# A change to a kernel

A Trainium2 kernel in Tile. Each change is traced through the code before it is run; then its result is given, and at the end why.

## The inputs

From the reference program:

~~~python
D_MODEL = 1024
BATCH = 1
SEQ = 512
DEPTH = 1
GRID_W = 64
CTX_LEN = 256
EPS = 1e-6
MLA_HEADS = 8
MLA_NOPE = 64
MLA_ROPE = 32
MLA_V_HEAD = 64
MLA_Q_LORA = 384
MLA_KV_LORA = 256
MLA_WIDTH = MLA_HEADS * MLA_V_HEAD
MLA_SCALE = (MLA_NOPE + MLA_ROPE) ** -0.5
ROPE_AXIS_DIM = MLA_ROPE // 2
ROPE_THETA = 10000.0
Q_BLOCK = 128
GLA_HEADS = 4
GLA_HEAD_K = 128
GLA_HEAD_V = 128
GLA_KEY = GLA_HEADS * GLA_HEAD_K
GLA_VALUE = GLA_HEADS * GLA_HEAD_V
GLA_QSCALE = GLA_HEAD_K ** -0.5
GATE_RANK = 16
GATE_NORM = 16.0
GLA_CHUNK = 64
D_FF = 2816
CONV_W = 3
IN_SPLITS = (MLA_Q_LORA, MLA_KV_LORA, MLA_ROPE, GLA_KEY, GLA_KEY, GLA_VALUE, GLA_VALUE, 2 * GATE_RANK, 2 * D_MODEL)
IN_COLS = sum(IN_SPLITS)
kernel_name = "hybrid_mla_gla_convglu_dit"
_drawn_inputs = setup_inputs
def setup_inputs(seed: int = 0) -> dict:
    key = jax.random.key(seed)
    ks = jax.random.split(key, 24)
    f32 = jnp.float32
    def normal(k, shape, s=1.0):
        return s * jax.random.normal(k, shape, f32)
    def dense(k, shape, fan_in, gain=1.0):
        return normal(k, shape, gain * fan_in ** -0.5)
    def norm_gain(k, shape):
        return 1.0 + normal(k, shape, 0.05)
    return {
        "x": normal(ks[0], (BATCH, SEQ, D_MODEL)),
        "c": normal(ks[1], (BATCH, D_MODEL)),
        "ctx": normal(ks[2], (BATCH, CTX_LEN, D_MODEL)),
        "c_ctx": normal(ks[3], (D_MODEL,)),
        "w_ada": dense(ks[4], (DEPTH, D_MODEL, 6 * D_MODEL), D_MODEL, 0.5),
        "b_ada": normal(ks[5], (DEPTH, 6 * D_MODEL), 0.01),
        "norm1_g": norm_gain(ks[6], (DEPTH, D_MODEL)),
        "w_in": dense(ks[7], (DEPTH, D_MODEL, IN_COLS), D_MODEL),
        "q_norm_g": norm_gain(ks[8], (DEPTH, MLA_Q_LORA)),
        "w_uq": dense(ks[9], (DEPTH, MLA_Q_LORA, MLA_HEADS * (MLA_NOPE + MLA_ROPE)), MLA_Q_LORA),
        "kv_norm_g": norm_gain(ks[10], (DEPTH, MLA_KV_LORA)),
        "w_ukv": dense(ks[11], (DEPTH, MLA_KV_LORA, MLA_HEADS * (MLA_NOPE + MLA_V_HEAD)), MLA_KV_LORA),
        "gla_w_decay": dense(ks[12], (DEPTH, 2, GATE_RANK, GLA_KEY), GATE_RANK),
        "gla_b_decay": normal(ks[13], (DEPTH, 2, GLA_KEY), 0.1),
        "gla_norm_g": norm_gain(ks[14], (DEPTH, GLA_HEAD_V)),
        "w_br_mla": dense(ks[15], (DEPTH, MLA_WIDTH, D_MODEL), MLA_WIDTH),
        "w_br_gla": dense(ks[16], (DEPTH, GLA_VALUE, D_MODEL), GLA_VALUE),
        "w_out": dense(ks[17], (DEPTH, D_MODEL, D_MODEL), D_MODEL),
        "norm2_g": norm_gain(ks[18], (DEPTH, D_MODEL)),
        "w_up": dense(ks[19], (DEPTH, D_MODEL, 2 * D_FF), D_MODEL),
        "conv_w": dense(ks[20], (DEPTH, CONV_W, CONV_W, D_FF), CONV_W * CONV_W),
        "conv_b": normal(ks[21], (DEPTH, D_FF), 0.01),
        "w_down": dense(ks[22], (DEPTH, D_FF, D_MODEL), D_FF),
        "final_g": norm_gain(ks[23], (D_MODEL,)),
    }
def setup_inputs(seed=0):
    import zlib
    import numpy as np
    out = dict(_drawn_inputs(seed))
    spreads = {}
    factors = {'ctx': 3.775,
     'c_ctx': 3.183,
     'b_ada': 5.415,
     'norm1_g': 4.866,
     'q_norm_g': 8.0,
     'w_uq': 4.111,
     'kv_norm_g': 8.0,
     'gla_w_decay': 3.211,
     'gla_b_decay': 8.0,
     'gla_norm_g': 8.0,
     'norm2_g': 3.533,
     'conv_b': 43.178}
    for name, (base, spread) in spreads.items():
        noise = np.random.default_rng([zlib.crc32(name.encode()), seed]).standard_normal(out[name].shape)
        drawn = base * np.exp(spread * noise) if base else spread * noise
        out[name] = jnp.asarray(drawn.astype(out[name].dtype))
    for name, factor in factors.items():
        out[name] = (out[name] * factor).astype(out[name].dtype)
    return out
~~~

## The kernel

This version passes the check below. Parts that the changes do not touch are left out, as marked.

~~~python
from contextlib import ExitStack
import numpy as np
import concourse.bass as bass
import concourse.tile as tile
from concourse import mybir
from concourse._compat import with_exitstack
F32 = mybir.dt.float32
F32R = mybir.dt.float32r
I32 = mybir.dt.int32
AF = mybir.ActivationFunctionType
ALU = mybir.AluOpType
AX = mybir.AxisListType
T = 512
C = 256
D = 1024
KT = 8
NH = 8
GH = 4
FF = 2816
NF = FF // 128
EPS = 1e-6
ATT_SCALE = 96.0 ** -0.5
GQ_SCALE = 128.0 ** -0.5
CQ, CKV, CKR, CGQ, CGK, CGV, CGR, CLOW, CGA, CGB = (
    0, 384, 640, 672, 1184, 1696, 2208, 2720, 2752, 3776)
ROWS = [("c", 8), ("c_ctx", 8), ("norm1_g", 8), ("b_ada", 48), ("q_norm_g", 3), ("kv_norm_g", 2),
# ... lines 27 to 32 left out
NROWS = _r
NROW1 = ROW0["q_norm_g"]
# ... lines 35 to 37 left out
    ident = np.eye(128, dtype=np.float32)
# ... lines 39 to 58 left out
NCONST = 128 * 2 + 64 + 2
@with_exitstack
def block_kernel(ctx: ExitStack, tc: tile.TileContext, p, out):
    nc = tc.nc
    V, A, G, PE, SY = nc.vector, nc.scalar, nc.gpsimd, nc.tensor, nc.sync
    cnt = [0]
    def tl(pool, shape, dt, tag, bufs=None):
        cnt[0] += 1
        kw = {} if bufs is None else {"bufs": bufs}
        return pool.tile(shape, dt, name=f"{tag}_{cnt[0]}", tag=tag, **kw)
    cpool = ctx.enter_context(tc.tile_pool(name="cpool", bufs=1))
    small = ctx.enter_context(tc.tile_pool(name="small", bufs=2))
    s4 = ctx.enter_context(tc.tile_pool(name="s4", bufs=30))
    st = ctx.enter_context(tc.tile_pool(name="st", bufs=4))
    psp = ctx.enter_context(tc.tile_pool(name="psp", bufs=4, space=bass.MemoryType.PSUM))
    A.preload_act_table_set("natural_log_exp_and_others")
    def pb():
        return tl(psp, [128, 512], F32, "pb", 4)
    def p2():
        return tl(psp, [128, 1024], F32, "p2", 2)
    def S4(shape, dt=F32R):
        return tl(s4, shape, dt, "s4")
    def S4f():
        return S4([128, 1024], F32)
    def sm(n, tag, bufs=2):
        return tl(small, [128, n], F32, tag, bufs)
    def raw_tile():
        return tl(st, [128, 1024], F32, "raw", 3)
    def whl():
        return tl(st, [128, 1024], F32R, "whi", 4), tl(st, [128, 1024], F32R, "wlo", 4)
    def f(ap):
        return ap.bitcast(F32)
    def tt(eng, out_, a, b, op):
        eng.tensor_tensor(out=out_, in0=a, in1=b, op=op)
    def sub(eng, out_, a, b):
        eng.tensor_tensor(out=out_, in0=a, in1=b, op=ALU.subtract)
    def split(hi, lo, src, eng=None):
        A.copy(hi, src)
        sub(eng or G, lo, src, f(hi))
    def mm3(o, sh, sl, mh, ml, first, last):
        PE.matmul(o, lhsT=sh, rhs=mh, start=first, stop=False)
        PE.matmul(o, lhsT=sh, rhs=ml, start=False, stop=False)
        PE.matmul(o, lhsT=sl, rhs=mh, start=False, stop=last)
    def mm(o, a, b, first=True, last=True):
        PE.matmul(o, lhsT=a, rhs=b, start=first, stop=last)
    def k3(t_, k, n):
        return t_[:, 0:k * n].rearrange("p (k n) -> p k n", k=k)
    def grp(ap, a):
        return ap.rearrange("p (a b) -> p a b", a=a)
    def rep(ap, a):
        return ap.rearrange("p (a b) -> p a b", a=1).broadcast_to([ap.shape[0], a, ap.shape[1]])
    def each(ap, n):
        return ap.rearrange("p (a b) -> p a b", b=1).broadcast_to([ap.shape[0], ap.shape[1], n])
    def rstd(ss, n, inv_n):
        v, r, t = sm(n, f"rv{n}"), sm(n, f"rr{n}"), sm(n, f"rt{n}")
        V.tensor_scalar(out=v, in0=ss, scalar1=inv_n, scalar2=EPS, op0=ALU.mult, op1=ALU.add)
        V.tensor_scalar(out=r.bitcast(I32), in0=v.bitcast(I32), scalar1=-0.5, scalar2=1597463007.0,
                        op0=ALU.mult, op1=ALU.add)
        V.tensor_scalar(out=v, in0=v, scalar1=-0.5, scalar2=None, op0=ALU.mult)
        for _ in range(3):
# ... lines 119 to 128 left out
        V.tensor_scalar(out=v, in0=ss, scalar1=-0.5 * inv_n, scalar2=-0.5 * EPS, op0=ALU.mult, op1=ALU.add)
        A.activation(r, v, AF.Ln, scale=-2.0)
        A.activation(r, r, AF.Exp, scale=-0.5)
# ... lines 132 to 139 left out
    def view(name):
        return p[name][0].rearrange("(k p) n -> p k n", p=128)
# ... lines 142 to 144 left out
    def load_cols(w, c0, n=128, k0=0, k1=KT):
        r = raw_tile()
        SY.dma_start(out=k3(r, k1 - k0, n), in_=w[:, k0:k1, c0:c0 + n])
        return r
    def split_w(r, n=1024, eng=None):
        h, l = whl()
        split(h[:, 0:n], l[:, 0:n], r[:, 0:n], eng)
        return h, l
    cst = tl(cpool, [128, NCONST], F32, "cst")
    pcol = tl(cpool, [128, 128], F32, "pcol")
    cwT = tl(cpool, [128, 198], F32, "cwT")
    ident = cst[:, 0:128]
# ... lines 157 to 166 left out
    def cols(name, j, n):
        return pcol[:, ROW0[name] + j:ROW0[name] + j + n]
    def col(name, j):
        return cols(name, j, 1)
    def mod_rows(o, piece):
        for rnd in range(2):
            for g in range(4):
                kt = 2 * g + rnd
                PE.matmul(o[32 * g:32 * g + 32, :], lhsT=cstat[:, kt, :], rhs=piece[:, kt, :],
                          start=(rnd == 0), stop=(rnd == 1))
    def mod_part(c0, acc, tile_):
        for k0 in (0, 4):
            r3 = k3(tile_(), 4, 256)
            SY.dma_start(out=r3, in_=w_ada[:, k0:k0 + 4, c0:c0 + 256])
            for k in range(4):
                c_ = cstat[:, k0 + k, 0:1]
                if k0 + k == 0:
                    V.tensor_scalar(out=acc, in0=r3[:, k, :], scalar1=c_, scalar2=None, op0=ALU.mult)
                else:
                    V.scalar_tensor_tensor(out=acc, in0=r3[:, k, :], scalar=c_, in1=acc, op0=ALU.mult, op1=ALU.add)
        return acc
    def mod_small(acc, dst, add_cols, mul_cols):
        ps = pb()
        for i in range(2):
            mm(ps[:, i:i + 1], acc[:, i * 128:(i + 1) * 128], ones[:, 0:1])
        tt(V, dst, ps[:, 0:2], add_cols, ALU.add)
        if mul_cols is not None:
            tt(V, dst, dst, mul_cols, ALU.mult)
    def mod_bcast(acc, dst):
        ps = pb()
        mm(ps[:, 0:256], ones, acc)
        tt(V, dst, dst, ps[:, 0:256], ALU.add)
    hTh = [S4([128, 2, 512]) for _ in range(4)]
    hTl = [S4([128, 2, 512]) for _ in range(4)]
    cTh = [S4([128, 4, 256]) for _ in range(2)]
    cTl = [S4([128, 4, 256]) for _ in range(2)]
    def lat(kt, a=0, n=512):
        return hTh[kt // 2][:, kt % 2, a:a + n], hTl[kt // 2][:, kt % 2, a:a + n]
    def cxt(kt, a=0, n=256):
        return cTh[kt // 4][:, kt % 4, a:a + n], cTl[kt // 4][:, kt % 4, a:a + n]
    def tok(kt, t):
        return lat(kt, t * 128, 128) if t < 4 else cxt(kt, (t - 4) * 128, 128)
    def proj(w, ps, tokens=lat, n=512):
        wh, wl = k3(w[0], 8, 128), k3(w[1], 8, 128)
        for k in range(KT):
            h_, l_ = tokens(k)
            mm3(ps[:, 0:n], wh[:, k, :], wl[:, k, :], h_, l_, k == 0, k == 7)
    LF = S4([128, 1024])
    lfs = LF[:, 0:768]
    WD = S4([128, 1024])
    wst, smask = WD[:, 0:512], f(WD)[:, 512:1024]
    oT = [None] * 4
    with tc.tile_pool(name="e1", bufs=1) as e1:
        def EK(n=768, dt=F32):
            return tl(e1, [128, n], dt, "kT", 4)
        def EP():
            return tl(e1, [128, 768], F32, "P", 4)
        qtab = tl(e1, [128, 512], F32, "qtab")
        X0 = tl(e1, [128, 512], F32, "X", 1)
        pk, pk2, pw = X0[:, 0:128], X0[:, 128:256], grp(X0[:, 256:512], 2)
        ktab = tl(e1, [128, 512], F32, "pl", 2)
        V.memset(cstat, 0.0)
        G.memset(f(WD), 0.0)
        def load_rows(eng, name, k):
            src = p[name]
            if name == "c_ctx":
                src = src.rearrange("(a b) -> a b", b=128)
            elif name == "gla_b_decay":
                src = src[0].rearrange("x (a b) -> (x a) b", b=128)
            else:
                src = src.rearrange("x (a b) -> (x a) b", b=128)
            r0 = ROW0[name]
            eng.dma_start(out=pk[r0:r0 + k, :] if r0 < NROW1 else pk2[r0 - NROW1:r0 - NROW1 + k, :], in_=src)
        def load_ada(j):
            a_, b_ = S4([128, 8, 128], F32), S4([128, 8, 128], F32)
            SY.dma_start(out=a_, in_=w_ada[:, :, j * 128:j * 128 + 128])
            SY.dma_start(out=b_, in_=w_ada[:, :, 1024 + j * 128:1024 + j * 128 + 128])
            return a_, b_
        kvw = [[S4([128, 4, 256]) for _ in range(2)] for _ in range(2)]
        def load_w(j):
            r = raw_tile()
            SY.dma_start(out=r[:, 0:640], in_=w_in[:, j, CQ:CQ + 640])
            split(kvw[j // 4][0][:, j % 4, :], kvw[j // 4][1][:, j % 4, :], r[:, 384:640])
            return split_w(r, 384)
        def load_x(t):
            x_t = S4([128, 1024], F32)
            src = p["x"][0, t * 128:(t + 1) * 128, :] if t < 4 else p["ctx"][0, (t - 4) * 128:(t - 3) * 128, :]
            SY.dma_start(out=x_t, in_=src)
            return x_t
        for i_, (name, k) in enumerate(ROWS):
            load_rows((A if i_ < 4 else G), name, k)
        SY.dma_start(out=cst, in_=p["consts"][:, 0:NCONST])
        xs = [load_x(t) for t in range(4)]
        junk = tl(e1, [128, 1024], mybir.dt.bfloat16, "ph", 2)
        def normalise(t0, n):
            ss = sm(n, f"ssx{n}")
            for t in range(n):
                A.activation(junk, xs[t0 + t], AF.Square, accum_out=ss[:, t:t + 1])
            r_ = rstd_exp(ss, n, 1.0 / D)
            for t in range(n):
                V.tensor_scalar(out=xs[t0 + t], in0=xs[t0 + t], scalar1=r_[:, t:t + 1], scalar2=None, op0=ALU.mult)
        ps0 = pb()
        PE.transpose(ps0[:, 0:NROW1], pk[0:NROW1, :], ident[0:NROW1, 0:NROW1])
        V.tensor_copy(pcol[:, 0:NROW1], ps0[:, 0:NROW1])
        cc = pcol[:, 0:16]
        se, sc_ = sm(16, "se", 1), sm(16, "sc_", 1)
        A.activation(se, cc, AF.Exp, scale=-1.0)
        V.tensor_scalar(out=se, in0=se, scalar1=1.0, scalar2=None, op0=ALU.add)
# ... lines 275 to 277 left out
        for dst, j in ((b1sc, 8), (b2sc, 32)):
            V.tensor_scalar(out=dst, in0=pcol[:, ROW0["b_ada"] + j:ROW0["b_ada"] + j + 8], scalar1=1.0, scalar2=None,
                            op0=ALU.add)
        shc, scc = tl(small, [128, 8, 2], F32, "shc", 1), tl(small, [128, 8, 2], F32, "scc", 1)
        def modulation(j, ada):
            mp = pb()
            mod_rows(mp[:, 0:128], ada[0])
            mod_rows(mp[:, 128:256], ada[1])
            rows = EP()[:, 0:256]
            V.tensor_copy(rows, mp[:, 0:256])
            mm(mp[:, 256:258], rows[:, 0:128], sel)
            mm(mp[:, 258:260], rows[:, 128:256], sel)
            V.tensor_scalar(out=shc[:, j, :], in0=mp[:, 256:258], scalar1=col("b_ada", j), scalar2=None, op0=ALU.add)
            V.tensor_scalar(out=scc[:, j, :], in0=mp[:, 258:260], scalar1=b1sc[:, j:j + 1], scalar2=col("norm1_g", j),
                            op0=ALU.add, op1=ALU.mult)
        def modulated(j, ctx_):
            n = 2 if ctx_ else 4
            tp = pb()
            for t in range(n):
                PE.transpose(tp[:, t * 128:(t + 1) * 128], xs[4 * ctx_ + t][:, j * 128:(j + 1) * 128], ident)
            ht = EP()
            A.activation(ht[:, 0:128 * n], tp[:, 0:128 * n], AF.Identity, scale=scc[:, j, ctx_:ctx_ + 1],
                         bias=shc[:, j, ctx_:ctx_ + 1])
            h_, l_ = cxt(j) if ctx_ else lat(j)
            V.tensor_copy(h_, ht[:, 0:128 * n])
            sub(G if ctx_ else V, l_, ht[:, 0:128 * n], f(h_))
        def load_misc():
            r = raw_tile()
            r3 = k3(r, 8, 64)
            SY.dma_start(out=r3[:, :, 0:32], in_=w_in[:, :, CKR:CKR + 32])
            SY.dma_start(out=r3[:, :, 32:64], in_=w_in[:, :, CLOW:CLOW + 32])
            mh, ml_ = S4([128, 8, 128]), S4([128, 8, 128])
            src = k3(raw_tile(), 8, 128)
            V.tensor_copy(src[:, :, 0:32], r3[:, :, 0:32])
            sw_o = src[:, :, 32:64].rearrange("p k (a s d) -> p k a s d", a=2, s=2)
            sw_i = r3[:, :, 0:32].rearrange("p k (a s d) -> p k a s d", a=2, s=2)
            lo_o = src[:, :, 64:128].rearrange("p k (x u d) -> p k x u d", x=2, u=2)
            lo_i = r3[:, :, 32:64].rearrange("p k (x d) -> p k x d", x=2)
            for s in range(2):
                V.tensor_copy(sw_o[:, :, :, s, :], sw_i[:, :, :, 1 - s, :])
                V.tensor_copy(lo_o[:, :, :, s, :], lo_i)
            split(mh, ml_, src, V)
            return mh, ml_
        ada = {0: load_ada(0)}
        wj = {0: load_w(0)}
        ada[1] = load_ada(1)
        normalise(0, 2)
        normalise(2, 2)
        modulation(0, ada[0])
        modulated(0, 0)
        accK, accQ, accR = p2(), p2(), pb()
        kb_ = [accK[:, 0:512], accK[:, 512:1024]]
        qb_ = [accQ[:, 0:512], accQ[:, 512:1024], accR]
        modulation(1, ada[1])
        def kv_w(j, k):
            return [kvw[j // 4][i][:, j % 4, k * 128:(k + 1) * 128] for i in range(2)]
        for j in range(8):
            if j + 2 < 8:
                ada[j + 2] = load_ada(j + 2)
            if j + 1 < 8:
                wj[j + 1] = load_w(j + 1)
                modulated(j + 1, 0)
            if j + 2 < 8:
                modulation(j + 2, ada[j + 2])
            if j == 5:
                G.dma_start(out=pw[:, 0, :], in_=p["conv_w"][0].rearrange("a b (c d) -> (a b c) d", d=128)[0:128])
                G.dma_start(out=pw[0:70, 1, :], in_=p["conv_w"][0].rearrange("a b (c d) -> (a b c) d", d=128)[128:198])
                G.dma_start(out=qtab, in_=p["consts"][:, NCONST:NCONST + 512])
                G.dma_start(out=ktab[0:64, :], in_=p["consts"][0:64, NCONST + 512:NCONST + 1024])
                xs += [load_x(4), load_x(5)]
                mwh, mwl = load_misc()
            h_, l_ = lat(j)
            for k in range(2):
                mm3(kb_[k], *kv_w(j, k), h_, l_, j == 0, j == 7)
            for k in range(3):
                ws = slice(k * 128, (k + 1) * 128)
                mm3(qb_[k], wj[j][0][:, ws], wj[j][1][:, ws], h_, l_, j == 0, j == 7)
        def spread(ps, r_, n):
            for t in range(n):
                mm(ps[:, t * 128:(t + 1) * 128], r_[:, t:t + 1].broadcast_to([128, 128]), ident)
        def squares(banks, n):
            sq = [EP() for _ in banks]
            for s_, b_ in zip(sq, banks):
                A.activation(s_[:, 0:128 * n], b_, AF.Square)
            return sq
        def factors(sq, n, width):
            ss = pb()
            for t in range(n):
                for k, s_ in enumerate(sq):
                    mm(ss[:, t:t + 1], s_[:, t * 128:(t + 1) * 128], ones[:, 0:1], k == 0, k == len(sq) - 1)
            return rstd_exp(ss[:, 0:n], n, 1.0 / width)
        kvLh, kvLl, kvC = S4([128, 2, 512]), S4([128, 2, 512]), S4([128, 4, 256])
        def kvl(k, t=None):
            if t is None:
                return (kvLh[:, k, :], kvLl[:, k, :]), (kvC[:, k, :], kvC[:, 2 + k, :])
            if t < 4:
                return kvLh[:, k, t * 128:(t + 1) * 128], kvLl[:, k, t * 128:(t + 1) * 128]
            a = (t - 4) * 128
            return kvC[:, k, a:a + 128], kvC[:, 2 + k, a:a + 128]
        def kv_norm(banks, rk, n, i):
            rp = pb()
            spread(rp, rk, n)
            rb = EP()
            A.copy(rb[:, 0:128 * n], rp[:, 0:128 * n])
            for k in range(2):
                kn = EP()
                V.scalar_tensor_tensor(out=kn[:, 0:128 * n], in0=banks[k], scalar=col("kv_norm_g", k),
                                       in1=rb[:, 0:128 * n], op0=ALU.mult, op1=ALU.mult)
                split(*kvl(k)[i], kn[:, 0:128 * n], V)
        mps = [None, None]
        def misc(i):
            mps[i] = pb()
            tokens, n = ((lat, 512), (cxt, 256))[i]
            for k in range(KT):
                h_, l_ = tokens(k)
                mm3(mps[i][:, 0:n], mwh[:, k, :], mwl[:, k, :], h_, l_, k == 0, k == 7)
            for d in range(2):
                src = mps[i][64 + 32 * d:96 + 32 * d, 0:n]
                hi = lfs[64 * d:64 * d + 32, 512 * i:512 * i + n]
                A.copy(hi, src)
                sub(V, lfs[64 * d + 32:64 * d + 64, 512 * i:512 * i + n], src, f(hi))
        sqk = squares(kb_, 4)
        normalise(4, 2)
        ps1 = pb()
        n2 = NROWS - NROW1
        PE.transpose(ps1[:, 0:n2], pk2[0:n2, :], ident[0:n2, 0:n2])
        V.tensor_copy(pcol[:, NROW1:NROWS], ps1[:, 0:n2])
        misc(0)
        rk = factors(sqk, 4, 256)
        qA, qB, qC = S4([128, 2, 512]), S4([128, 2, 512]), S4([128, 2, 512])
        qch = [qA[:, 0, :], qA[:, 1, :], qC[:, 0, :]]
        qcl = [qB[:, 0, :], qB[:, 1, :], qC[:, 1, :]]
        for k in range(3):
            g_ = col("q_norm_g", k)
            A.activation(qch[k], qb_[k], AF.Copy, scale=g_)
            V.scalar_tensor_tensor(out=qcl[k], in0=qb_[k], scalar=g_, in1=f(qch[k]), op0=ALU.mult, op1=ALU.subtract)
        for j in range(2):
            modulated(j, 1)
        kv_norm(kb_, rk, 4, 0)
        for j in range(2, 8):
            modulated(j, 1)
        sqq = squares(qb_, 4)
        accC = pb()
        cb_ = [accC[:, 0:256], accC[:, 256:512]]
        for j in range(8):
            h_, l_ = cxt(j)
            mm3(cb_[0], *kv_w(j, 0), h_, l_, j == 0, False)
            mm3(cb_[1], *kv_w(j, 1), h_, l_, False, j == 7)
        rq = factors(sqq, 4, 384)
        misc(1)
        rkc = factors(squares(cb_, 2), 2, 256)
        rbq = pb()
        spread(rbq, rq, 4)
        tt(V, qtab, qtab, rbq, ALU.mult)
        rot, rot2 = EP(), EP()
        tt(V, rot[0:32, 0:512], mps[0][0:32, :], ktab[0:32, :], ALU.mult)
        tt(V, rot2[0:32, 0:512], mps[0][32:64, :], ktab[32:64, :], ALU.mult)
        tt(V, rot[0:32, 0:512], rot[0:32, 0:512], rot2[0:32, 0:512], ALU.add)
        A.copy(rot[0:32, 512:768], mps[1][0:32, 0:256])
        Vh = [S4([128, 2, 512]) for _ in range(3)]
        Vl = [S4([128, 2, 512]) for _ in range(3)]
        wvh, wvl = whl()
        wkh, wkl = whl()
        for k in range(2):
            r = raw_tile()
            SY.dma_start(out=r, in_=w_ukv[:, k, :])
            r4 = r.rearrange("p (h s d) -> p h s d", h=8, s=2)
            for s, (h_, l_) in ((1, (wvh, wvl)), (0, (wkh, wkl))):
                hv, lv = grp(h_[:, k * 512:(k + 1) * 512], 8), grp(l_[:, k * 512:(k + 1) * 512], 8)
                A.copy(hv, r4[:, :, s, :])
                sub(G, lv, r4[:, :, s, :], f(hv))
        def values(t):
            ps = pb()
            for k in range(2):
                sh, sl = kvl(k, t)
                mm3(ps, sh, sl, wvh[:, k * 512:(k + 1) * 512], wvl[:, k * 512:(k + 1) * 512], k == 0, k == 1)
            A.copy(Vh[t // 2][:, t % 2, :], ps)
            sub(V, Vl[t // 2][:, t % 2, :], ps, f(Vh[t // 2][:, t % 2, :]))
        for t in range(2):
            values(t)
        kv_norm(cb_, rkc, 2, 1)
        kTh, kTl = [EK(768, F32R), EK(768, F32R)], [EK(768, F32R), EK(768, F32R)]
        for i in range(2):
            for a in (64, 96):
                A.copy(kTh[i][a:a + 32, :], rot[0:32, :])
                if i == 0:
                    sub(V, kTl[i][a:a + 32, :], rot[0:32, :], f(kTh[0][a:a + 32, :]))
                else:
                    V.tensor_copy(kTl[i][a:a + 32, :], kTl[0][a:a + 32, :])
        for t in range(2, 6):
            values(t)
        r = raw_tile()
        for d in range(2):
            G.dma_start(out=r[64 * d:64 * d + 16, 0:512], in_=p["gla_w_decay"][0, d])
        wd2 = S4([128, 2, 512])
        for d in range(2):
            rw = slice(64 * d, 64 * d + 16)
            split(wd2[rw, 0, :], wd2[rw, 1, :], r[rw, 0:512], V)
            for n in range(3):
                G.dma_start(out=wst[64 * d + 16 * n:64 * d + 16 * n + 16, :], in_=wd2[rw, n % 2, :])
        tp = pb()
        PE.transpose(tp[:, 0:128], pw[:, 0, :], ident)
        PE.transpose(tp[:, 128:198], pw[0:70, 1, :], ident[0:70, 0:70])
        V.tensor_copy(cwT, tp[:, 0:198])
        wqh, wql = [], []
        for k in range(3):
            r = raw_tile()
            SY.dma_start(out=r[:, 0:768], in_=w_uq[:, k, :])
            r3 = grp(r[:, 0:768], 8)
            h_, l_ = whl()
            h3, l3 = grp(h_, 8), grp(l_, 8)
            A.copy(h3[:, :, 0:96], r3)
            sub(G, l3[:, :, 0:96], r3, f(h3[:, :, 0:96]))
            for z in (h3, l3):
                src = f(z)[:, :, 64:96].rearrange("p h (a s d) -> p h a s d", a=2, s=2)
                dst = z[:, :, 96:128].rearrange("p h (a s d) -> p h a s d", a=2, s=2)
                for s in range(2):
                    V.tensor_copy(dst[:, :, :, s, :], src[:, :, :, 1 - s, :])
            wqh.append(h3)
            wql.append(l3)
        kps = [None]
        def prep_q(h):
            qp = pb()
            for k in range(3):
                mm3(qp, wqh[k][:, h, :], wql[k][:, h, :], qch[k], qcl[k], k == 0, k == 2)
            X = tl(e1, [128, 512], F32, "X", 1)
            tt(V, X, qp, qtab, ALU.mult)
            q2 = S4([128, 2, 512])
            split(q2[:, 0, :], q2[:, 1, :], X)
            return q2
        def prep_k(h):
            i, pr = h % 2, h // 2
            if i == 0:
                kp = p2()
                for (a, b, n) in ((0, 512, 0), (512, 768, 1)):
                    for k in range(2):
                        ws = slice(k * 512 + pr * 128, k * 512 + (pr + 1) * 128)
                        mh, ml = kvl(k)[n]
                        mm3(kp[:, a:b], wkh[:, ws], wkl[:, ws], mh, ml, k == 0, k == 1)
                kps[0] = kp
            A.copy(kTh[i][0:64, :], kps[0][64 * i:64 * i + 64, 0:768])
            sub(V, kTl[i][0:64, :], kps[0][64 * i:64 * i + 64, 0:768], f(kTh[i][0:64, :]))
        def softmax(h, q2):
            i = h % 2
            P = []
            for n in range(4):
                cs = slice(n * 128, (n + 1) * 128)
                sp = p2()
                for (a, b) in ((0, 512), (512, 768)):
                    mm3(sp[:, a:b], q2[:, 0, cs], q2[:, 1, cs], kTh[i][:, a:b], kTl[i][:, a:b], True, True)
                mx, rs = sm(1, "mx", 4), sm(1, "rs", 4)
                V.tensor_reduce(out=mx, in_=sp[:, 0:768], op=ALU.max, axis=AX.X, negate=True)
                pt = EP()
                A.activation(pt, sp[:, 0:768], AF.Exp, bias=mx, accum_out=rs)
                V.reciprocal(rs, rs)
# ... lines 533 to 535 left out
        def attend(h, P):
            i, pr = h % 2, h // 2
            po = pb()
            vs = slice(pr * 128, (pr + 1) * 128)
            for half in range(2):
                for kk in range(3):
                    tp = pb()
                    for m in range(2):
                        for n in range(2):
                            PE.transpose(tp[:, m * 256 + n * 128:m * 256 + (n + 1) * 128],
                                         P[2 * half + n][:, (2 * kk + m) * 128:(2 * kk + m + 1) * 128], ident)
                    ph, pl = tl(e1, [128, 512], F32R, "ph", 2), tl(e1, [128, 512], F32R, "pl", 2)
                    A.copy(ph, tp)
                    sub(V, pl, tp, f(ph))
                    for m in range(2):
                        kt = 2 * kk + m
                        mm3(po[:, half * 256:(half + 1) * 256], Vh[kk][:, m, vs], Vl[kk][:, m, vs],
                            ph[:, m * 256:(m + 1) * 256], pl[:, m * 256:(m + 1) * 256], kt == 0, kt == 5)
            if i == 0:
                oT[pr] = S4([128, 2, 512])
            rw = slice(64 * i, 64 * i + 64)
            A.copy(oT[pr][rw, 0, :], po[rw, :])
            sub(V, oT[pr][rw, 1, :], po[rw, :], f(oT[pr][rw, 0, :]))
        q2 = prep_q(0)
        prep_k(0)
        for h in range(NH):
            P = softmax(h, q2)
# ... lines 563 to 565 left out
            attend(h, P)
    glav = [S4([128, 2, 512], F32) for _ in range(3)]
    for half in range(2):
        wv = []
        for k0 in (0, 4):
            r = raw_tile()
            SY.dma_start(out=k3(r, 4, 256), in_=w_in[:, k0:k0 + 4, CGV + half * 256:CGV + half * 256 + 256])
            h_, l_ = split_w(r)
            for k in range(4):
                wv.append((k3(h_, 4, 256)[:, k, :], k3(l_, 4, 256)[:, k, :]))
        for t in range(6):
            ps = pb()
            for k in range(KT):
                sh, sl = tok(k, t)
                mm3(ps[:, 0:256], sh, sl, wv[k][0], wv[k][1], k == 0, k == 7)
            A.copy(glav[t // 2][:, t % 2, half * 256:half * 256 + 256], ps[:, 0:256])
    yT = [None] * GH
    m1 = [None] * 4
    gt1 = S4([128, 1024], F32)
    G.dma_start(out=gt1, in_=p["b_ada"][0:1, 2048:3072].broadcast_to([128, 1024]))
    with tc.tile_pool(name="egl", bufs=1) as eg:
# ... lines 587 to 589 left out
        def E2(tag, n, bufs):
            return tl(eg, [128, 2, n], F32, tag, bufs)
        def w2():
            return tl(eg, [128, 512], F32, "w2", 2)
        def proj_kq(h):
            wk = split_w(load_cols(w_in, CGK + h * 128))
            kp = p2()
            proj(wk, kp)
            proj(wk, kp[:, 512:768], cxt, 256)
            gk = tl(eg, [128, 768], F32, "gk", 1)
            A.copy(gk, kp[:, 0:768])
            wq = split_w(load_cols(w_in, CGQ + h * 128))
            qp = pb()
# ... lines 603 to 606 left out
        def decay(h):
            zp, zc = p2(), [pb(), pb()]
            T1, T2, C1, C2 = E2("T1", 512, 2), E2("T2", 512, 2), E2("C1", 256, 1), E2("C2", 256, 1)
            for d in range(2):
                rw = slice(64 * d, 64 * d + 64)
                wd = wst[rw, h * 128:(h + 1) * 128]
                mm(zp[:, d * 512:(d + 1) * 512], wd, lfs[rw, 0:512])
                mm(zc[d][:, 0:256], wd, lfs[rw, 512:768])
# ... lines 615 to 642 left out
        def g8(t_):
            return t_.rearrange("p d (a b) -> p (d a) b", a=4)
        def apply(kq, dec):
            gk, gq = kq
            T1, T2, C1, C2, ml = dec
            Qp, Qi = S4([128, 2, 512], F32), S4([128, 2, 512], F32)
            tt(G, C1, rep(gk[:, 512:768], 2), C1, ALU.mult)
            tt(V, Qp, rep(gq, 2), T1, ALU.mult)
            tt(V, T2, rep(gk[:, 0:512], 2), T2, ALU.mult)
            tt(V, g8(T1), g8(T2), each(ml[:, 2, :], 128), ALU.mult)
            tt(V, g8(Qi), g8(Qp), each(ml[:, 0, :], 128), ALU.mult)
            return Qp, Qi
        ORDER = ([0, 1, 2, 3], [3, 2, 1, 0])
        def vh(h, t):
            return glav[t // 2][:, t % 2, h * 128:(h + 1) * 128]
        def states(h, dec):
            T1, T2, C1, C2, ml = dec
            tp, tc_ = p2(), pb()
            for d in range(2):
                for t in range(2):
                    PE.transpose(tc_[:, d * 256 + t * 128:d * 256 + (t + 1) * 128], C1[:, d, t * 128:(t + 1) * 128], ident)
            V.tensor_copy(C2, grp(tc_, 2))
            for d in range(2):
                for t in ORDER[d][:3]:
                    PE.transpose(tp[:, d * 512 + t * 128:d * 512 + (t + 1) * 128], T1[:, d, t * 128:(t + 1) * 128], ident)
            A.copy(T1[:, 0, 0:384], tp[:, 0:384])
            A.copy(T1[:, 1, 128:512], tp[:, 640:1024])
            up = p2()
            St = tl(eg, [128, 2, 4, 128], F32, "S", 1)
# ... lines 672 to 677 left out
            for d in range(2):
                A.copy(St[:, d, ORDER[d][0], :], up[:, d * 512:d * 512 + 128])
            for n in range(3):
                for d in range(2):
# ... lines 682 to 686 left out
        def output(h, dec, Q, St):
            K = dec[1]
# ... lines 689 to 691 left out
            for t in range(4):
                c0, c1 = slice(t * 128, t * 128 + 64), slice(t * 128 + 64, t * 128 + 128)
                cs = slice(t * 128, t * 128 + 128)
                mm(xp[:, c0], K[:, 1, cs], Qp[:, 1, c0])
                mm(xp[0:64, c1], K[:, 0, c0], Qp[:, 0, c1])
                mm(xp[64:128, c1], K[:, 1, c1], Qp[:, 1, c1])
                ys = slice(t * 64, t * 64 + 64)
                mm(yp[0:64, ys], K[:, 0, c0], Qp[:, 0, c0])
                mm(yp[64:128, ys], K[:, 0, c1], Qp[:, 0, c1])
            Am = w2()
            tt(V, grp(Am, 4), grp(xp, 4), rep(twice_diag, 4), ALU.mult)
            for hf in range(2):
                rw = slice(64 * hf, 64 * hf + 64)
                V.copy_predicated(grp(Am, 4)[rw, :, rw], below.bitcast(I32).rearrange("p (a b) -> p a b", a=1)[rw]
                                  .broadcast_to([64, 4, 64]), grp(yp[rw, :], 4))
            op = pb()
            for t in range(4):
                cs = slice(t * 128, (t + 1) * 128)
                mm(op[:, cs], Qi[:, 0, cs], St[:, 0, t, :], True, False)
                mm(op[:, cs], Qi[:, 1, cs], St[:, 1, t, :], False, False)
                mm(op[:, cs], Am[:, cs], vh(h, t), False, True)
            on = w2()
            A.activation(on, op, AF.Square)
# ... lines 715 to 719 left out
        def sigmoid(dst, ps):
            A.activation(dst, ps, AF.Exp, scale=-1.0)
            A.activation(dst, dst, AF.Ln, bias=1.0)
            A.activation(dst, dst, AF.Exp, scale=-1.0)
        def gate_out(h, on):
# ... lines 725 to 731 left out
            for t in range(4):
                cs = slice(t * 128, (t + 1) * 128)
                PE.transpose(tp[:, cs], on[:, cs], ident)
            V.scalar_tensor_tensor(out=gr, in0=tp, scalar=col("gla_norm_g", 0), in1=gr, op0=ALU.mult, op1=ALU.mult)
            yT[h] = S4([128, 2, 512])
            split(yT[h][:, 0, :], yT[h][:, 1, :], gr, V)
        def merge_mla(j):
            wga = split_w(load_cols(w_in, CGA + j * 128))
# ... lines 740 to 743 left out
            wbm = split_w(load_cols(w_brm, j * 128, k1=4), 512)
            bm = pb()
            for k in range(4):
                mm3(bm, k3(wbm[0], 4, 128)[:, k, :], k3(wbm[1], 4, 128)[:, k, :], oT[k][:, 0, :], oT[k][:, 1, :], k == 0,
                    k == 3)
            if j % 2 == 0:
                m1[j // 2] = S4([128, 2, 512], F32)
            tt(V, m1[j // 2][:, j % 2, :], bm, sg, ALU.mult)
        dec = decay(0)
        kq = proj_kq(0)
        Q = apply(kq, dec)
        for h in range(GH):
            St = states(h, dec)
            on = output(h, dec, Q, St)
            if h + 1 < GH:
                ndec = decay(h + 1)
                kq = proj_kq(h + 1)
            gate_out(h, on)
            if h + 1 < GH:
                dec = ndec
                Q = apply(kq, dec)
            part = mod_part(2048 + h * 256, tl(eg, [128, 256], F32, "mp", 1), S4f)
            for j in (2 * h, 2 * h + 1):
                merge_mla(j)
            mod_bcast(part, gt1[:, h * 256:(h + 1) * 256])
    emf = ctx.enter_context(tc.tile_pool(name="emf", bufs=1))
    x2 = [tl(emf, [128, 1024], F32, f"x2{t}") for t in range(4)]
    for t in range(4):
        SY.dma_start(out=x2[t], in_=p["x"][0, t * 128:(t + 1) * 128, :])
    mg = [None] * 8
    wo = []
    def load_wo(k):
        r = raw_tile()
        SY.dma_start(out=r, in_=w_out[:, k, :])
        h_, l_ = S4([128, 1024]), S4([128, 1024])
        split(h_, l_, r, V if k in (5, 7) else G)
        wo.append((h_, l_))
    with tc.tile_pool(name="emg", bufs=1) as em_:
        for j in range(8):
            part = mod_part(3072 + j * 256, tl(em_, [128, 256], F32, "mp", 2), raw_tile)
            wgb = split_w(load_cols(w_in, CGB + j * 128))
            gb = pb()
            proj(wgb, gb)
            wbg = split_w(load_cols(w_brg, j * 128, k1=4), 512)
            bg = pb()
            for k in range(4):
                mm3(bg, k3(wbg[0], 4, 128)[:, k, :], k3(wbg[1], 4, 128)[:, k, :], yT[k][:, 0, :], yT[k][:, 1, :], k == 0,
                    k == 3)
            sg = tl(em_, [128, 512], F32, "sg", 2)
            A.activation(sg, gb, AF.Sigmoid)
            tt(V, sg, bg, sg, ALU.mult)
            tt(V, sg, sg, m1[j // 2][:, j % 2, :], ALU.add)
            mg[j] = S4([128, 2, 512])
            split(mg[j][:, 0, :], mg[j][:, 1, :], sg, V)
            if j in (2, 4, 5, 6):
                load_wo(len(wo))
            if j < 4:
                mod_small(part, modsh2[:, 2 * j:2 * j + 2], cols("b_ada", 24 + 2 * j, 2), None)
            else:
                j2 = 2 * j - 8
                mod_small(part, modsc2[:, j2:j2 + 2], b2sc[:, j2:j2 + 2], cols("norm2_g", j2, 2))
        for k in range(4, 8):
            load_wo(k)
        h2h = [S4([128, 2, 512]) for _ in range(4)]
        h2l = [S4([128, 2, 512]) for _ in range(4)]
        for t in range(4):
            cs = slice(t * 128, (t + 1) * 128)
            mp = p2()
            for k in range(8):
                for half in range(2):
                    hs = slice(half * 512, (half + 1) * 512)
                    mm3(mp[:, hs], mg[k][:, 0, cs], mg[k][:, 1, cs], wo[k][0][:, hs], wo[k][1][:, hs], k == 0, k == 7)
            xn = tl(em_, [128, 1024], F32, "xn", 2)
            for half in range(2):
                hs = slice(half * 512, (half + 1) * 512)
                tt(V, xn[:, hs], mp[:, hs], gt1[:, hs], ALU.mult)
                tt(V, x2[t][:, hs], x2[t][:, hs], xn[:, hs], ALU.add)
            s2 = sm(1, "s2")
            A.activation(xn, x2[t], AF.Square, accum_out=s2)
            r2 = rstd(s2, 1, 1.0 / D)
            V.tensor_scalar(out=xn, in0=x2[t], scalar1=r2, scalar2=None, op0=ALU.mult)
            for kk in range(2):
                tp = pb()
                for k in range(4):
                    PE.transpose(tp[:, k * 128:(k + 1) * 128], xn[:, (4 * kk + k) * 128:(4 * kk + k + 1) * 128], ident)
                ht = tl(em_, [128, 4, 128], F32, "ht2", 2)
                for k in range(4):
                    kt = 4 * kk + k
                    V.tensor_scalar(out=ht[:, k, :], in0=tp[:, k * 128:(k + 1) * 128], scalar1=modsc2[:, kt:kt + 1],
                                    scalar2=modsh2[:, kt:kt + 1], op0=ALU.mult, op1=ALU.add)
                for k in range(2):
                    split(h2h[2 * kk + k][:, :, cs], h2l[2 * kk + k][:, :, cs], ht[:, 2 * k:2 * k + 2, :], V)
    with tc.tile_pool(name="eff", bufs=1) as ef:
        fg = tl(ef, [128, 1024], F32, "fg")
        gt2 = tl(ef, [128, 1024], F32, "gt2")
        G.dma_start(out=gt2, in_=p["b_ada"][0:1, 5120:6144].broadcast_to([128, 1024]))
        G.dma_start(out=fg, in_=p["final_g"].rearrange("(a b) -> a b", a=1).broadcast_to([128, 1024]))
        hid = []
        def up_weights(i):
            return split_w(load_cols(w_up, FF + i * 128)), split_w(load_cols(w_up, i * 128))
        def up_mm(w, ps, a, b):
            for w_, p_ in zip(w, ps):
                wh, wl = k3(w_[0], 8, 128), k3(w_[1], 8, 128)
                for k in range(KT):
                    mm3(p_[:, a:b], wh[:, k, :], wl[:, k, :], h2h[k // 2][:, k % 2, a:b], h2l[k // 2][:, k % 2, a:b],
                        k == 0, k == 7)
        def up_out(i, ps):
            gp, vp = ps
            ac = tl(ef, [128, 512], F32, "ac", 2)
            def cw(dy, dx):
                n = ((dy + 1) * 3 + dx + 1) * NF + i
                return cwT[:, n:n + 1]
# ... lines 856 to 867 left out
            tt(V, ac, vp, ac, ALU.mult)
            hd = S4([128, 2, 512])
            split(hd[:, 0, :], hd[:, 1, :], ac, V)
            hid.append(hd)
        w01 = [up_weights(i) for i in range(2)]
# ... lines 873 to 879 left out
        for i in range(2, NF):
            w = up_weights(i)
            if i in (4, 8, 12, 16):
                part = mod_part(5120 + (i - 4) * 64, tl(ef, [128, 256], F32, "mp", 1), raw_tile)
            ps = (pb(), pb())
            up_mm(w, ps, 0, 512)
            up_out(i, ps)
            if i in (5, 9, 13, 17):
                mod_bcast(part, gt2[:, (i - 5) * 64:(i - 1) * 64])
        acc = []
        for t in range(4):
            if t < 2:
                z = p2()
                acc.append([z[:, 0:512], z[:, 512:1024]])
            else:
                acc.append([pb(), pb()])
        def down(k, t, half, w):
            cs, hs = slice(t * 128, (t + 1) * 128), slice(half * 512, (half + 1) * 512)
            mm3(acc[t][half], hid[k][:, 0, cs], hid[k][:, 1, cs], w[0][:, hs], w[1][:, hs], k == 0, k == NF - 1)
        def down_weights(k):
            r = raw_tile()
            SY.dma_start(out=r, in_=w_down[:, k, :])
            return split_w(r)
        NL = 4
# ... lines 904 to 909 left out
        for t in range(4):
            o_t = tl(ef, [128, 1024], F32, "ot", 1)
            ss = sm(2, "ssf")
            for half in range(2):
                hs = slice(half * 512, (half + 1) * 512)
                for n in range(NL):
                    down(NF - NL + n, t, half, wl_[n])
# ... lines 917 to 927 left out
TC_KW = {"schedule_with_timeline_sim": True}
_INS = ["x", "c", "ctx", "c_ctx", "w_ada", "b_ada", "norm1_g", "w_in", "q_norm_g", "w_uq", "kv_norm_g", "w_ukv",
        "gla_w_decay", "gla_b_decay", "gla_norm_g", "w_br_mla", "w_br_gla", "w_out", "norm2_g", "w_up", "conv_w",
        "conv_b", "w_down", "final_g"]
def kernel(**inputs):
# ... lines 933 to 936 left out
    for name in _INS + ["consts"]:
        a = _constants() if name == "consts" else np.ascontiguousarray(inputs[name])
        arrays[f"in_{name}_dram"] = a
        args[name] = nc.dram_tensor(f"in_{name}_dram", a.shape, mybir.dt.from_np(a.dtype), kind="ExternalInput").ap()
    out = nc.dram_tensor("out_0_dram", (1, T, D), F32, kind="ExternalOutput").ap()
# ... lines 942 to 946 left out
~~~

## The check

Each version is built for the chip and then run in the instruction-level simulator with its race detector on. The run must end, and the outputs must be finite and agree with the reference within bounds. A version can fail by a data race, a semaphore race, a deadlock, NaN or inf, wrong values, a read of memory that it has not written, or a refusal by the build. The simulator fills memory that was never written with NaN and refuses most reads of bytes that still belong to an earlier tile. Tile gives a tile its slot at its first write; tiles of one tag take their slots in the order in which the code first writes them, while other ready work may be reordered; a deadlock over slots is found when the kernel is built.

## Change 1, to the kernel above

~~~diff
--- before.py
+++ after.py
@@ -318,6 +318,18 @@
                 V.tensor_copy(lo_o[:, :, :, s, :], lo_i)
             split(mh, ml_, src, V)
             return mh, ml_
+        def decay_weights():
+            r = raw_tile()
+            for d in range(2):
+                SY.dma_start(out=r[64 * d:64 * d + 16, 0:512], in_=p["gla_w_decay"][0, d])
+            wd2 = S4([128, 2, 512])
+            for d in range(2):
+                rw = slice(64 * d, 64 * d + 16)
+                split(wd2[rw, 0, :], wd2[rw, 1, :], r[rw, 0:512], V)
+            for d in range(2):
+                rw = slice(64 * d, 64 * d + 16)
+                for n in range(3):
+                    SY.dma_start(out=f(wst)[64 * d + 16 * n:64 * d + 16 * n + 16, :], in_=f(wd2)[rw, n % 2, :])
         ada = {0: load_ada(0)}
         wj = {0: load_w(0)}
         ada[1] = load_ada(1)
@@ -344,8 +356,20 @@
                 G.dma_start(out=pw[0:70, 1, :], in_=p["conv_w"][0].rearrange("a b (c d) -> (a b c) d", d=128)[128:198])
                 G.dma_start(out=qtab, in_=p["consts"][:, NCONST:NCONST + 512])
                 G.dma_start(out=ktab[0:64, :], in_=p["consts"][0:64, NCONST + 512:NCONST + 1024])
+                mwh, mwl = load_misc()
+            if j == 2:
                 xs += [load_x(4), load_x(5)]
-                mwh, mwl = load_misc()
+            if j == 3:
+                normalise(4, 2)
+                decay_weights()
+            if j >= 4:
+                modulated(2 * j - 8, 1)
+                modulated(2 * j - 7, 1)
+            if j == 6:
+                ps1 = pb()
+                n2 = NROWS - NROW1
+                PE.transpose(ps1[:, 0:n2], pk2[0:n2, :], ident[0:n2, 0:n2])
+                V.tensor_copy(pcol[:, NROW1:NROWS], ps1[:, 0:n2])
             h_, l_ = lat(j)
             for k in range(2):
                 mm3(kb_[k], *kv_w(j, k), h_, l_, j == 0, j == 7)
@@ -397,12 +421,12 @@
                 A.copy(hi, src)
                 sub(V, lfs[64 * d + 32:64 * d + 64, 512 * i:512 * i + n], src, f(hi))
         sqk = squares(kb_, 4)
-        normalise(4, 2)
-        ps1 = pb()
-        n2 = NROWS - NROW1
-        PE.transpose(ps1[:, 0:n2], pk2[0:n2, :], ident[0:n2, 0:n2])
-        V.tensor_copy(pcol[:, NROW1:NROWS], ps1[:, 0:n2])
-        misc(0)
+        accC = pb()
+        cb_ = [accC[:, 0:256], accC[:, 256:512]]
+        for j in range(8):
+            h_, l_ = cxt(j)
+            mm3(cb_[0], *kv_w(j, 0), h_, l_, j == 0, False)
+            mm3(cb_[1], *kv_w(j, 1), h_, l_, False, j == 7)
         rk = factors(sqk, 4, 256)
         qA, qB, qC = S4([128, 2, 512]), S4([128, 2, 512]), S4([128, 2, 512])
         qch = [qA[:, 0, :], qA[:, 1, :], qC[:, 0, :]]
@@ -411,27 +435,19 @@
             g_ = col("q_norm_g", k)
             A.activation(qch[k], qb_[k], AF.Copy, scale=g_)
             V.scalar_tensor_tensor(out=qcl[k], in0=qb_[k], scalar=g_, in1=f(qch[k]), op0=ALU.mult, op1=ALU.subtract)
-        for j in range(2):
-            modulated(j, 1)
+        misc(0)
+        rot, rot2 = EP(), EP()
         kv_norm(kb_, rk, 4, 0)
-        for j in range(2, 8):
-            modulated(j, 1)
         sqq = squares(qb_, 4)
-        accC = pb()
-        cb_ = [accC[:, 0:256], accC[:, 256:512]]
-        for j in range(8):
-            h_, l_ = cxt(j)
-            mm3(cb_[0], *kv_w(j, 0), h_, l_, j == 0, False)
-            mm3(cb_[1], *kv_w(j, 1), h_, l_, False, j == 7)
+        rkc = factors(squares(cb_, 2), 2, 256)
+        misc(1)
         rq = factors(sqq, 4, 384)
-        misc(1)
-        rkc = factors(squares(cb_, 2), 2, 256)
+        tt(V, rot[0:32, 0:512], mps[0][0:32, :], ktab[0:32, :], ALU.mult)
+        tt(V, rot2[0:32, 0:512], mps[0][32:64, :], ktab[32:64, :], ALU.mult)
+        kv_norm(cb_, rkc, 2, 1)
         rbq = pb()
         spread(rbq, rq, 4)
         tt(V, qtab, qtab, rbq, ALU.mult)
-        rot, rot2 = EP(), EP()
-        tt(V, rot[0:32, 0:512], mps[0][0:32, :], ktab[0:32, :], ALU.mult)
-        tt(V, rot2[0:32, 0:512], mps[0][32:64, :], ktab[32:64, :], ALU.mult)
         tt(V, rot[0:32, 0:512], rot[0:32, 0:512], rot2[0:32, 0:512], ALU.add)
         A.copy(rot[0:32, 512:768], mps[1][0:32, 0:256])
         Vh = [S4([128, 2, 512]) for _ in range(3)]
@@ -455,7 +471,6 @@
             sub(V, Vl[t // 2][:, t % 2, :], ps, f(Vh[t // 2][:, t % 2, :]))
         for t in range(2):
             values(t)
-        kv_norm(cb_, rkc, 2, 1)
         kTh, kTl = [EK(768, F32R), EK(768, F32R)], [EK(768, F32R), EK(768, F32R)]
         for i in range(2):
             for a in (64, 96):
@@ -466,15 +481,6 @@
                     V.tensor_copy(kTl[i][a:a + 32, :], kTl[0][a:a + 32, :])
         for t in range(2, 6):
             values(t)
-        r = raw_tile()
-        for d in range(2):
-            G.dma_start(out=r[64 * d:64 * d + 16, 0:512], in_=p["gla_w_decay"][0, d])
-        wd2 = S4([128, 2, 512])
-        for d in range(2):
-            rw = slice(64 * d, 64 * d + 16)
-            split(wd2[rw, 0, :], wd2[rw, 1, :], r[rw, 0:512], V)
-            for n in range(3):
-                G.dma_start(out=wst[64 * d + 16 * n:64 * d + 16 * n + 16, :], in_=wd2[rw, n % 2, :])
         tp = pb()
         PE.transpose(tp[:, 0:128], pw[:, 0, :], ident)
         PE.transpose(tp[:, 128:198], pw[0:70, 1, :], ident[0:70, 0:70])
@@ -780,7 +786,8 @@
         wo.append((h_, l_))
     with tc.tile_pool(name="emg", bufs=1) as em_:
         for j in range(8):
-            part = mod_part(3072 + j * 256, tl(em_, [128, 256], F32, "mp", 2), raw_tile)
+            part = mod_part(3072 + j * 256, tl(em_, [128, 256], F32, "mp", 2),
+                            lambda: tl(em_, [128, 1024], F32, "xn", 2))
             wgb = split_w(load_cols(w_in, CGB + j * 128))
             gb = pb()
             proj(wgb, gb)
~~~

### Trace

1. Hunks in order.
- H1: new `decay_weights()`: one "raw" tile, `wd2` ("s4"), DMAs on SY instead of G, copy into `wst` through `f()` views.
- H2: in the j loop, `load_x(4)`, `load_x(5)` move to j=2; `normalise(4, 2)` and `decay_weights()` run at j=3; two `modulated(·, 1)` per trip at j≥4 ("pb", "P"); the `pk2` transpose runs at j=6.
- H3: `accC` ("pb") and the context matmuls move before `factors(sqk…)`.
- H4: `misc(0)` comes later; `rot, rot2` are created earlier; `rkc`, `misc(1)`, `rq`, the two rot products, `kv_norm(cb_…)` and `rbq` are reordered ("pb" and "P", 4 slots each).
- H5, H6: the old `kv_norm(cb_…)` call and the old decay block are removed.
- H7: `mod_part` stages in tag "xn" (2 slots, pool `emg`) instead of "raw".

2. H1, engine legality. Does the SY copy cast? The Trainium skill, "DMA: Bandwidth & Descriptors", states that a cast needs the GpSimd queue and that a float32r destination always casts. `out=f(wst)` and `in_=f(wd2)` are both F32, so this is a plain SBUF to SBUF copy. Rows written are 0–47 and 64–111. `G.memset(f(WD), 0.0)` earlier covers 48–63 and 112–127, which `wst[rw, …]` reads with 64 rows. `wd2[rw, n % 2, :]` is written by `split` on partitions 0–15 and 64–79 before the copy. Legal and written.

3. H1, "raw" (3 slots). At j=3 the order is `load_w(4)`, then the decay tile. Each is released after its splits. At j=5 `load_w(6)` is followed by two tiles in `load_misc`, unchanged. Apart from the first tile of `load_misc`, whose copies write the second, no holder depends on a later "raw" tile, and those two fit in the 3 slots.

4. H2, data order. `modulation(j + 2)` runs for j≤5, ahead of the new block in each trip. Trip j=4 reads `scc` for 0 and 1, j=5 for 2 and 3, j=6 for 4 and 5, j=7 for 6 and 7. Index 7 is written at j=5. `xs[4]`, `xs[5]` are loaded at j=2 and normalised at j=3, before the first transpose at j=4. All of `cxt(0..7)` is written by the end of the loop, before H3 reads it. `pcol[:, NROW1:NROWS]` is written at j=6; its readers `col("q_norm_g")` and `col("kv_norm_g")` come after the loop.

5. H2, slots in the loop. "pb": `accR` is pinned from j=0 and three slots rotate; `tp`, `mp` and `ps1` each release after a reader that needs only one "P" tile, itself short-lived. "s4" (30): fixed holders are hT 8, cT 4, LF, WD, kvw 4, which is 18, with cT first written at j=4 and LF after the loop. `xs[0..3]` live until `modulated(7, 0)` at j=6, `xs[4..5]` from j=2 to j=7: 24. At j=3, ada[5] adds 2, ada[4] having been released by `modulation(4)` at j=2; `wd2` adds 1 briefly. At j=5, ada[7] adds 2 and `mh`, `ml_` add 2: 28 at most. Under 30.

6. H3, accumulation flags. `accC` is one bank. Only the first matmul of `cb_[0]` at j=0 has `start=True`; `cb_[1]` finds clear bits and overwrites, on disjoint columns 256–511. That is the one-start idiom of the Trainium skill, "PSUM — Partial Sum Buffer". Sound.

7. H3/H4, "pb" holders with their last reader.
- `accR` = `qb_[2]`: `squares(qb_, 4)`, third tile.
- `accC`: `banks[k]` in `kv_norm(cb_, rkc, 2, 1)`.
- `mps[0]`: `tt(V, rot…)` and `tt(V, rot2…)`.
- `mps[1]`: `A.copy(rot[0:32, 512:768], mps[1][0:32, 0:256])`.

8. "pb" in first-write order. accR, accC: 2. `ss` of `rk` takes the third and releases after `rstd_exp`. `mps[0]`: 3. `rp` of the first `kv_norm`: 4, released by `A.copy(rb…)`. Next is `ss` of `rkc`, then `mps[1]`, `ss` of `rq`, `rp` of the second `kv_norm`, `rbq`. Before `ss` of `rkc` one slot is free, two once accR is released. Whether accR is released depends on "P".

9. "P" in first-write order (4 slots). `rot, rot2 = EP(), EP()` take no slot at creation. sqk[0], sqk[1] are released after `factors(sqk…)`. First `kv_norm`: rb, kn, kn, all released after the splits. Then sqq[0], sqq[1], sqq[2]: 3 slots, read last by `factors(sqq, 4, 384)`. All three are written, so accR is released, and "pb" holds accC and `mps[0]`.

10. `squares(cb_, 2)` comes next and needs two tiles: `sq = [EP() for _ in banks]` with two banks. sqc[0] takes the fourth slot. sqc[1] is the fifth live tile. Can any of the four be released?
- sqc[0] is read in `factors` by `mm(ss[:, t:t + 1], s_[…], …, k == 0, k == len(sq) - 1)`. At t=0: k=0 reads sqc[0], k=1 reads sqc[1] and accumulates into the same column. At t=1: k=0 reads sqc[0] again and writes the same `ss` tile with `start=True`, after the t=0, k=1 write. So the last read of sqc[0] follows a read of sqc[1]; sqc[0] cannot release first.
- sqq[0..2] are read by the matmuls into `ss` of `rq`. "pb" has two free slots. Tiles of one tag are first written in code order: `ss` of `rkc` is first written at t=0, k=0, which needs only sqc[0], and takes slot 3. `mps[1]` takes slot 4. `ss` of `rq` needs a fifth.

11. Can a "pb" holder free a slot for `ss` of `rq`?
- `ss` of `rkc` is released after `rstd_exp` reads columns 0:2, which needs sqc[1].
- accC is read by the square into sqc[1] and by `kv_norm(cb_…)`, which needs `rkc`.
- `mps[0]` needs `rot` and `rot2` written, both "P" tiles first written after sqc[1].
- `mps[1]` needs `rot` written.
Every holder depends on sqc[1] or a later "P" tile. sqc[1] needs a "P" slot from sqq, which needs `ss` of `rq`, which needs a "pb" slot. The cycle is closed and rests only on slot counts and the write order of each tag.

12. Against the passing order: there `rq = factors(sqq, 4, 384)` ran before `squares(cb_, 2)`, so the three sqq tiles were released before the two context squares, and "P" never held five. The swap in H4 creates the fifth tile. Lines 132–139 (`rstd_exp`) are left out; the cycle uses only its argument `ss[:, 0:n]`.

13. H5, H6. The removed blocks reappear earlier: `kvC` is written before `values(4)` reads it, `wst` before `decay`. They carry no explicit waits.

14. H7. `mod_part` takes two "xn" tiles of [128, 1024] F32 per call, the same size as the tag's other tiles, each released after four V instructions that read it and `acc`. The later `xn` tiles of the t loop follow in order. No growth in space and no cycle.

15. Weighing. H1, H2, H3, H5–H7 close. The one fault is the slot cycle of steps 10 and 11 between "P" and "pb", certain under the stated first-write order. A deadlock over slots is found when the kernel is built, so the forecast is a deadlock reported at build, before any simulated access.

Verdict before the run: it deadlocks (chance of passing: 6 in 100).

### Result

The version deadlocked.

~~~text
DeadlockException: Deadlock detected!
Tile whi_222_1093 (needed by I-1095, InstTensorCopy from kernel.py::495) is waiting for a slot of tag 'whi' of pool 'st' (bufs=4); all of that tag's slots are held by whi_198_985, whi_200_987, whi_216_1073, whi_219_1083.
Tile raw_551_2657 (needed by I-2658, InstDMACopy from kernel.py::578) is waiting for a slot of tag 'raw' of pool 'st' (bufs=3); all of that tag's slots are held by raw_221_1091, raw_539_2489, raw_542_2495.
Tile P_177_888 (needed by I-890, InstActivation from kernel.py::385) is waiting for a slot of tag 'P' of pool 'e1' (bufs=4); all of that tag's slots are held by P_173_881, P_174_882, P_175_883, P_176_887.
Tile pb_183_934 (needed by I-935, InstMatmult from kernel.py::103) is waiting for a slot of tag 'pb' of pool 'psp' (bufs=4); all of that tag's slots are held by pb_158_759, pb_166_835, pb_178_891, pb_182_905.
If the tiles on a line above must be live at the same time, raise bufs= for their tag or give some of them another tag.
  line 949, in kernel: with tile.TileContext(nc, **TC_KW) as tc:
~~~

## Trying a fix

Steps 10 and 11 found it. `P_177` is `sqc[1]`; `P_173` to `P_175` are the `sqq` tiles and `P_176` is `sqc[0]`. `pb_183` is the `ss` of `rq`, behind `accC`, `mps[0]`, the `ss` of `rkc` and `mps[1]`. The repair reads `sqq` before `squares(cb_, 2)`.

~~~diff
--- before.py
+++ after.py
@@ -440,7 +440,7 @@
         kv_norm(kb_, rk, 4, 0)
         sqq = squares(qb_, 4)
+        rq = factors(sqq, 4, 384)
         rkc = factors(squares(cb_, 2), 2, 256)
         misc(1)
-        rq = factors(sqq, 4, 384)
         tt(V, rot[0:32, 0:512], mps[0][0:32, :], ktab[0:32, :], ALU.mult)
         tt(V, rot2[0:32, 0:512], mps[0][32:64, :], ktab[32:64, :], ALU.mult)
~~~

The `ss` of `rq` is now the third "pb" tile beside `accC` and `mps[0]`, and its matmuls free the three `sqq` slots before the context squares. Later, `rot`, `rot2`, `rb` and one `kn` fill "P", and the second `kn` follows the first one's split. "pb" peaks at four with releasable scratch. The remaining risk is a fault outside these tags that the build stop hid, such as the `f(wst)` copies. Chance of passing: 88 in 100.

The patched version passed the check.

The run confirms that reading `sqq` before `squares(cb_, 2)` opens the cycle, and it shows no second fault; the patched version was not run on a chip. The patch cures the fault for the check. It gives up only H4's placing of `rkc` and `misc(1)` ahead of `rq`. Moving `rkc` ahead of `sqq = squares(qb_, 4)` would also fit the counts, but is not run. The other hunks passed together, and no run tested one alone.

## Why change 1 failed

The rule comes from the check's description of Tile: a tile takes its slot at its first write, and tiles of one tag are first written in code order. The original kernel was protected by running `rq = factors(sqq, 4, 384)` before `squares(cb_, 2)`, so the query squares had left "P" before the context squares asked for slots. The build emits no program.

On a chip. The build stops while the instructions are being ordered, so no program exists and nothing reaches a chip.

The trace in hindsight. Steps 10 and 11 decided it, and the patched version, which restores the order that step 12 named, passed.

Step 5 has two false statements. "cT first written at j=4" holds for `cTh[0]`, `cTl[0]`; `cTh[1]`, `cTl[1]` are first written at j=6, by `modulated(4, 1)`. The reader of `ps1` is said to need "only one "P" tile"; `V.tensor_copy(pcol[:, NROW1:NROWS], …)` needs none. The bound of 28 stands.

Step 12 places `rstd_exp` in left-out lines 132–139. The printed lines 129–131, with `AF.Ln` and `AF.Exp`, are likely part of its body, which would put its head in left-out lines 119–128; the cycle did not need them. Step 14's "read it and `acc`" is false for the first V instruction of each `mod_part` call, a `tensor_scalar` that only writes `acc`; its conclusion stands.

The failing result bears out step 9: `rot` and `rot2` are absent from the holders.

To carry over. When a change reorders producers and consumers of pool tiles, list each tag's live tiles in first-write order. At every full tag, check that some holder can be released: its last reader may need a later tile, of this tag or another, only where that tile can get its slot without the tile that waits here.
